# A change to a kernel

A Trainium2 kernel in raw Bass. Each change is traced through the code before it is run; then its result is given, and at the end why.

## The inputs

From the reference program:

~~~python
D_MODEL = 2048
BATCH = 1
SEQ = 256
DEPTH = 1
MIX_WIDTH = D_MODEL // 2
N_BRANCHES = 3
EPS = 1e-6
CHUNK = 128
GM_WIDTH = MIX_WIDTH
GM_GROUP_CH = 128
GM_GROUPS = GM_WIDTH // GM_GROUP_CH
S5_WIDTH = MIX_WIDTH
S5_GROUP_CH = 16
S5_GROUPS = S5_WIDTH // S5_GROUP_CH
S5_STATE = 64
DT_MIN = 1e-3
DT_MAX = 1e-1
SB_WIDTH = MIX_WIDTH
SB_HEAD_DIM = 128
SB_HEADS = SB_WIDTH // SB_HEAD_DIM
SB_BLOCK = 128
PROJ_COLS = 2 * GM_WIDTH + S5_WIDTH + 3 * SB_WIDTH + N_BRANCHES * D_MODEL
D_FF = 4 * D_MODEL
CHUNK_2 = 64
D_A = 768
K_A = 31
POOL_WINDOWS = (2, 4, 8, 16)
N_POOL_GROUPS = 4
POOL_GROUP = 128
D_B = N_POOL_GROUPS * POOL_GROUP
D_C = 768
K_C = 3
D_IN = 2 * D_A + D_B + 3 * D_C
N_BRANCH = 3
D_FF_2 = 4 * D_MODEL
_first_inputs = second_inputs
_narrow_inputs = second_inputs
_drawn_inputs = setup_inputs
def setup_inputs(seed=0):
    out = dict(first_inputs(seed))
    for name, value in second_inputs(seed + 1).items():
        if name != "x":
            out[name + "_2"] = value
    return out
def setup_inputs(seed=0):
    import zlib
    import numpy as np
    out = dict(_drawn_inputs(seed))
    spreads = {}
    factors = {'gm_norm_g': 3.339,
     's5_lambda_re': 64.0,
     's5_lambda_im': 30.184,
     's5_log_dt': 30.168,
     's5_b_re': 42.136,
     's5_b_im': 42.216,
     's5_c_re': 41.984,
     's5_c_im': 41.72,
     's5_b_glu': 29.852}
    for name, (base, spread) in spreads.items():
        noise = np.random.default_rng([zlib.crc32(name.encode()), seed]).standard_normal(out[name].shape)
        drawn = base * np.exp(spread * noise) if base else spread * noise
        out[name] = __import__('jax').numpy.asarray(drawn.astype(out[name].dtype))
    for name, factor in factors.items():
        out[name] = (out[name] * factor).astype(out[name].dtype)
    return out
~~~

## The kernel

This version passes the check below. Parts that the changes do not touch are left out, as marked.

~~~python
from contextlib import ExitStack
import numpy as np
import concourse.bass as bass
from concourse import mybir
F32 = mybir.dt.float32
F32R = mybir.dt.float32r
ALU = mybir.AluOpType
ACT = mybir.ActivationFunctionType
P = 128
D = 2048
L = 256
EPS = 1e-6
NRAW = 4
NSPL = 4
AHEAD = 2
POOL_W = (2, 4, 8, 16)
PI_DOWN = 3.1415925
VECS = ("norm1_g", "norm2_g", "g_mix_2", "g_mlp_2", "gm_b_s", "ln_g_a_2", "ln_b_a_2", "b_dw_a_2", "pool_scale_2", "final_g",
        "s5_d")
NVEC = 118
V_N1, V_N2, V_MIX, V_MLP, V_GB, V_LG, V_LB, V_DB, V_PS, V_FIN, V_SD = 0, 16, 32, 48, 64, 72, 78, 84, 90, 94, 110
def consts():
# ... lines 23 to 35 left out
def build(nc, a, out):
    ctx = ExitStack()
    def sem(name):
        return ctx.enter_context(nc.semaphore(name))
    def sb(name, shape, dt=F32, to=ctx):
        n = int(np.prod(shape[1:]))
        whole = -(-n // 32) * 32
        t = to.enter_context(nc.sbuf_tensor(name, [P, whole], dt))
        names = "abc"[:len(shape) - 1]
        return t[:, 0:n].rearrange(f"p ({' '.join(names)}) -> p {' '.join(names)}", **dict(zip(names, shape[1:])))
    def row(ap, n):
        return ap.rearrange("(a n) -> a n", a=1).to_broadcast([P, n])
# ... lines 48 to 51 left out
    def block(name, w, nk, c0, n=512):
        B[name] = len(plan)
        plan.append((w, nk, c0, n))
    def mlp_blocks(tag, wi, wo):
        for j in range(9):
            if j < 8:
                for b in range(2):
                    block(("h" + tag, j, b), wi, 16, 1024 * j + 512 * b)
            if j > 0:
                for c in range(4):
                    block(("o" + tag, j - 1, c), wo[1024 * (j - 1):1024 * j, :], 8, 512 * c)
# ... lines 63 to 103 left out
    NU = len(units)
    def first(*name):
        return U0[B[name]]
    def last(*name):
        return UE[B[name]]
    GATES = [(g, c) for g, cs in (("ga", range(4)), ("gb", range(3)), ("gc", range(4)), ("gb", (3,)), ("g2b", range(4)),
                                  ("g2c", range(4)), ("g2a", range(4))) for c in cs]
    GN = {g: n for n, g in enumerate(GATES)}
# ... lines 112 to 134 left out
    hid_turned, hid_hi, hid_lo = sem("hidden_turned"), sem("hidden_hi"), sem("hidden_lo")
    ld_hid = sem("ld_hidden")
    za_sig, ua_prod, pads = sem("glu2_sigmoid"), sem("glu2_product"), sem("pads")
    ca_tap, bn, bn_sqrt, ln_done, lg_sig, va_done = (sem("ca_" + n) for n in ("tap", "stats", "sqrt", "norm", "sigmoid", "silu"))
    zc_prod, cc_tap, vc_done = sem("cc_product"), sem("cc_tap"), sem("cc_out")
    pool_hi = sem("pool_hi")
    x5_done, y_out, y_out_a = sem("final_gain"), sem("final_out"), sem("final_out_scalar")
    X = sb("X", [P, 2, D])
    XTH, XTL = sb("XTH", [P, 16, L], F32R), sb("XTL", [P, 16, L], F32R)
    RAW = [sb(f"RAW{i}", [P, 2, 512]) for i in range(NRAW)]
    WH = [sb(f"WH{i}", [P, 2, 512], F32R) for i in range(NSPL)]
    WL = [sb(f"WL{i}", [P, 2, 512], F32R) for i in range(NSPL)]
    pre = ExitStack()
    BS = sb("BS", [P, 2, 1024], to=pre)
    ABT = sb("ABT", [P, 2, 8, P], to=pre)
    pre.close()
    YAH, YAL = sb("YAH", [P, 8, L], F32R), sb("YAL", [P, 8, L], F32R)
    CST = sb("CST", [P, 5 * P])
    VEC = sb("VEC", [P, NVEC])
    DWT = sb("DWT", [P, 6, 34])
    ST = sb("ST", [P, 160])
    GBP = sb("GBP", [P, 2, 512])
    GB = [GBP[:, i, :] for i in range(2)]
    PR = GBP[:, :, :].rearrange("p a n -> p (a n)")[:, 0:768].rearrange("p (k j) -> p k j", j=32)
    JK = sb("JK", [P, 512])
    IDENT, TRI, ONES = CST[:, 0:P], CST[:, P:2 * P], CST[:, 2 * P:3 * P]
    AFTER, BOUND = CST[:, 3 * P:4 * P], CST[:, 4 * P:5 * P]
    ACC = ctx.enter_context(nc.psum_tensor("ACC", [P, 4, 512], F32))
    TB = [ctx.enter_context(nc.psum_tensor(f"TB{i}", [P, 512], F32)) for i in range(4)]
    st_used = [0]
    def stat(n):
        st_used[0] += n
        return ST[:, st_used[0] - n:st_used[0]]
    def sum_stat(n):
        return stat(2 * n).rearrange("p (h c) -> p h c", h=2)
    SUMS = [sum_stat(2 if r == 1 else 4) for r in range(7)]
    TOT, RS = [stat(2) for _ in range(7)], [stat(2) for _ in range(7)]
    R_X0, R_V, R_1, R_2, R_3, R_4, R_5 = range(7)
    SQUARED = (8, 12, 20, 28, 36, 44, 52)
    WIDTH = (D, 1024, D, D, D, D, D)
    R23 = stat(2)
    gain_x2 = stat(16)
    BNS, MV, LRS = [stat(12) for _ in range(2)], [stat(2) for _ in range(2)], [stat(1) for _ in range(2)]
    def rooted_at(r):
        return 3 * r + 3
    one = ExitStack()
    UT = sb("UT", [P, 8, L], to=one)
    GR = sb("GR", [P, 4096], to=one)
    s5 = ExitStack()
    CT = sb("CT", [P, 2, 1024], to=s5)
    CA_ = sb("CAK", [P, 2, 1024], to=s5)
    SS = sb("SS", [P, 2, 32, P], to=s5)
    AP = sb("AP", [P, 3, 32, 8], to=s5)
    A1 = sb("A1", [P, 2, 32], to=s5)
    TMP = sb("TMP", [P, 2, 2, 512], to=s5)
    s5.close()
    QKV = sb("QKV", [P, 2, 3072], to=one)
    QT = sb("QT", [P, 8, L], to=one)
    KT = sb("KT", [P, 8, L], to=one)
    SG = sb("SG", [P, 2, D], to=one)
    BGL = sb("BGL", [P, 1024], to=one)
    one.close()
    VG = GR[:, 0:2048].rearrange("p (a n) -> p a n", a=2)
    WS = GR[:, 2048:3072].rearrange("p (g s) -> p g s", g=8)
    GMG = GR[:, 3072:4096]
    UG = [GR[:, 3072:4096].rearrange("p (a n) -> p a n", a=2), X[:, 1, 0:1024].rearrange("p (a n) -> p a n", a=2)]
    SGA = GR[:, :].rearrange("p (a n) -> p a n", a=2)
    pool = SS[:, :, :, :].rearrange("p a j t -> p (a j t)")
    XS = pool[:, 0:4096].rearrange("p (a n) -> p a n", a=2)
    XST = pool[:, 4096:8192].rearrange("p (k t) -> p k t", k=16)
    BT = X[:, 0, :].rearrange("p (a q s) -> p a q s", a=2, q=8)
    XIN = X[:, 1, :].rearrange("p (a n) -> p a n", a=2)
    UP = X[:, 1, :].rearrange("p (q n) -> p q n", q=8)
    K0 = JK[:, 0:256].rearrange("p (q c) -> p q c", q=8)
    HW = 384
    SCAN = 3 * 29
    ZSb, SPb = QKV[:, 0, 0:4 * HW], QKV[:, 1, 0:4 * HW]
    ABZ = [pool[:, 4096 + 1024 * i:5120 + 1024 * i] for i in range(4)]
    CTV, CAV = ([t[:, i, :].rearrange("p (j c) -> p j c", c=32) for i in range(2)] for t in (CT, CA_))
    m1 = ExitStack()
    YB, HB, XB, HT, YT = {}, {}, {}, {}, {}
    YB["1"] = sb("YBH1", [P, 8, L], F32R, m1), sb("YBL1", [P, 8, L], F32R, m1)
    HB["1"] = [sb(f"HB{i}1", [P, 2, 512], F32, m1) for i in range(2)]
    HT["1"], YT["1"] = sb("HT1", [P, 2, 4, P], F32, m1), sb("YT1", [P, 8, P], F32, m1)
    XB["1"] = sb("XBH1", [P, 16, L], F32R, m1), sb("XBL1", [P, 16, L], F32R, m1)
    m1.close()
    two = ExitStack()
    MG = sb("MG", [P, 2, D], to=two)
    ZA = MG[:, :, :].rearrange("p a n -> p (a n)")[:, 0:3072].rearrange("p (a n) -> p a n", a=2)
    ZB = MG[:, :, :].rearrange("p a n -> p (a n)")[:, 3072:4096].rearrange("p (a n) -> p a n", a=2)
    ZCb = sb("ZCb", [P, 2 * 2304], to=two)
    ZC = ZCb[:, :].rearrange("p (a n) -> p a n", a=2)
    SG2 = ZCb[:, 0:2 * D].rearrange("p (a n) -> p a n", a=2)
    UA = sb("UA", [P, 6, 30 + L], to=two)
    CA = sb("CA", [P, 6, L], to=two)
    VT = sb("VT", [P, 2, 768], to=two)
    PC = sb("PC", [P, 6, 2 + L], to=two)
    GBT = sb("GBT", [P, 6, L], to=two)
    PM = sb("PM", [P, 4, 2, L], to=two)
    PT = sb("PT", [P, 4, L], to=two)
    WG = sb("WG", [P, 4, P], to=two)
    WGC = sb("WGC", [P, 6, L], to=two)
    two.close()
    BG = VT[:, :, :].rearrange("p a n -> p (a n)")
    FG = ZCb[:, 0:D]
    m2 = ExitStack()
    FG2 = sb("FG2", [P, D], F32, m2)
    YB["2"] = sb("YBH2", [P, 8, L], F32R, m2), sb("YBL2", [P, 8, L], F32R, m2)
    HB["2"] = [sb(f"HB{i}2", [P, 2, 512], F32, m2) for i in range(2)]
    HT["2"], YT["2"] = sb("HT2", [P, 2, 4, P], F32, m2), sb("YT2", [P, 8, P], F32, m2)
    XB["2"] = sb("XBH2", [P, 16, L], F32R, m2), sb("XBL2", [P, 16, L], F32R, m2)
    m2.close()
    TBU, used = {}, [0] * 4
    def banks(task, n, of):
        for i in range(n):
            b = of[i % len(of)]
            used[b] += 1
            TBU[task, i] = (b, used[b])
    banks("ab", 4, (0, 1, 2, 3))
    banks("ut", 4, (0, 1, 2, 3))
    for r in range(4):
        banks(("bu", r), 4, (0, 1, 2, 3))
    banks("k0", 1, (0,))
    banks("gm0", 4, (2, 3))
    banks("gm1", 4, (2, 3))
    for n in range(4):
        banks(("y", n), 1, (n,))
    banks("glu", 4, (0, 1, 2, 3))
    banks("at_t", 8, (0, 1, 2, 3))
    for hg in range(2):
        banks(("at_z", hg), 4, (0, 1, 2, 3))
        banks(("at_c", hg), 4, (0, 1, 2, 3))
        banks(("at_o", hg), 2, (0, 1))
    for task in ("m1", "x1"):
        banks(task, 8, (0, 1, 2, 3))
    banks("x2", 8, (0, 1, 2, 3))
    banks("ua", 3, (0, 1))
    for task, n in (("gbt", 3), ("pc", 3), ("pm", 2), ("wg", 2)):
        banks(task, n, (2, 3))
    banks("ca", 4, (0, 1))
    banks("lg", 3, (0, 1))
    for task in ("m2", "x3"):
        banks(task, 8, (0, 1, 2, 3))
    YA0 = {"gm0": 0, "gm1": 2, ("at_o", 0): 4, ("at_o", 1): 6}
    HN = {(tag, j, b): 16 * n + 2 * j + b for n, tag in enumerate("12") for j in range(8) for b in range(2)}
    TX0 = {"m1": 0, "x1": 8, "x2": 16, "m2": 24, "x3": 32}
    PUT0 = {"gt": 0, "yb": 4, "yc2": 8, "ya2": 11}
    before, behind = [[] for _ in range(NU + 1)], [[] for _ in range(NU + 1)]
    def at(task, unit, steps=1, pace=1.0):
        for i in range(steps):
            behind[unit + int(i / pace)].append(task)
    def at_front(task, unit):
        before[unit].append(task)
    at_front("x_split", 0)
    at("x_split", 0, 7)
    at("s5_par", 7, 3)
    at("x_norm", 10, 5)
    at("s5_mat", 14, 8)
    at("ab", 22, 2)
    at("s5_out", 23, 6)
    at("ut", 25)
    for r in range(4):
        at(("bu", r), 27 + r)
    at("s5_out", 29, 6)
    at("k0", 36)
    at("scan", 35, 71, 0.79)
    for n in range(4):
        at(("y", n), 35 + int(71 / 0.79) + n // 2)
    at(("ev", "s5in"), 14)
    at(("ev", "s5in"), 15)
    for name in ("v", "u", "glu"):
        for c in range(2):
            at(("ev", name), last(name, c))
    for c in range(6):
        at(("ev", "qkv"), max(last("qkv", c), 128))
    at("gm_tril", 32)
    at("v_norm", 32, 3)
    at("gm0", 41, 4)
    at("gm1", 49, 4)
    at("s5_gelu", 128)
    at("gt", 129, 4)
    at("glu_gate", 177, 4)
    at("at_t", 181, 8)
    for hg in range(2):
        at(("at_z", hg), 189 + 9 * hg)
        at(("at_s", hg), 190 + 9 * hg, 4)
        at(("at_c", hg), 195 + 9 * hg)
        at(("at_e", hg), 196 + 9 * hg)
        at(("at_o", hg), 197 + 9 * hg)
# ... lines 324 to 328 left out
    for br in ("ba", "bc", "bb", "b2b", "b2c", "b2a"):
        for c in range(4):
            at_front(("branch", br), last(br, c) + (1 if (br, c) in (("bb", 3), ("b2a", 3)) else 2))
    for tag, br, w in (("m1", "bb", "wo1"), ("m2", "b2a", "wo2")):
        for c in range(4):
            at(("turn", tag), last(br, c) + 3, 2)
# ... lines 335 to 371 left out
    x0 = a["x"][0].rearrange("(h p) n -> p h n", p=P)
    o = out[0].rearrange("(h p) n -> h p n", p=P)
    bg1, bg2 = a["b_gate"][0], a["b_gate_2"][0].rearrange("(n d) -> n d", n=3)
    GBIAS = {"ga": bg1[0], "gb": bg1[1], "gc": bg1[2], "g2a": bg2[0], "g2b": bg2[1], "g2c": bg2[2]}
    def evicted(e, *name):
        b = B[name]
        e.wait_ge(acc[b % 2], b // 2 + 1)
    def multiplied(e, *name):
        e.wait_ge(mm, last(*name) + 1)
    def filled(e, *use):
        b, n = TBU[use]
        e.wait_ge(full[b], n)
        return TB[b]
    def emptied(e, *use):
        b, n = TBU[use]
        e.wait_ge(free[b], n)
    def freed(ins, *use):
        ins.then_inc(free[TBU[use][0]], 1)
    def by_tokens(y):
        return y.rearrange("p k (t i) -> p t k i", t=8)
    def run(e, stream, tasks):
        live = {name: make() for name, make in tasks.items()}
        for u in range(NU + 1):
            stream(u, lambda: [next(live[t], None) for t in before[u] if t in live])
            for t in behind[u]:
                if t in live:
                    next(live[t], None)
    blk = ctx.enter_context(nc.Block())
    @blk.sync
    def _(e):
        e.dma_start(VEC[:, :], a["vecs"]).then_inc(ld["vec"], 16)
        early = [(XST[:, 2 * k:2 * k + 2, :], a["x_t"][2 * P * k:2 * P * (k + 1), :].rearrange("(k p) t -> p k t", p=P), ld_xt[k])
                 for k in range(8)]
        early.append((PR[:, 0:3, :], a["s5_p"], ld["s5p"]))
        early += [(XS[:, :, 256 * k:256 * k + 256], x0[:, :, 256 * k:256 * k + 256], ld_x0[k]) for k in range(8)]
        early.append((CST[:, :], a["cst"], ld["cst"]))
        early += [(BS[:, k, :], a["s5_bs"][:, k, :], ld["s5bt"]) for k in range(2)]
        early += [(CT[:, k, :], a["s5_ct"][:, k, :], ld["s5c"]) for k in range(2)]
        early += [(X[:, 0, 512 * k:512 * k + 512], a["s5_bt"][:, 512 * k:512 * k + 512], ld["s5b"]) for k in range(4)]
        early.append((GMG, row(a["gm_norm_g"][0], 1024), ld["gmg"]))
        early += [(WS[:, 4 * k:4 * k + 4, :], a["gm_wt"][:, 4 * k:4 * k + 4, :], ld["gw"]) for k in range(2)]
        early.append((DWT[:, :, :], a["taps"], ld["dw"]))
        for u in range(NU):
            if u < len(early):
                dst, src, landed = early[u]
                e.dma_start(dst, src).then_inc(landed, 16)
            for n, (g, c) in enumerate(GATES):
                if u == first(g, c) + 6:
                    if n >= 2:
                        evicted(e, *GATES[n - 2])
                    else:
                        e.wait_ge(c_done, 6)
                    e.dma_start(GB[n % 2], row(GBIAS[g][512 * c:512 * c + 512], 512)).then_inc(ld_gb[n % 2], 16)
            if u == 132:
                for k in range(4):
                    emptied(e, ("y", k), 0)
                e.dma_start(BGL[:, :], row(a["s5_b_glu"][0], 1024)).then_inc(ld["bgl"], 16)
            if u == first("wo1", 0) + 10:
                filled(e, "m1", 6)
                filled(e, "m1", 7)
                e.dma_start(X[:, :, :], x0).then_inc(ld["x"], 16)
            if u == first("za", 0) + 6:
                multiplied(e, "o1", 7, 3)
                e.dma_start(FG, row(a["final_g"], D)).then_inc(ld["fg"], 16)
                e.dma_start(BG, row(a["b_glu_2"][0], 1536)).then_inc(ld["bglu2"], 16)
                e.dma_start(PM[:, :, :, :], a["pmat"]).then_inc(ld["pm"], 16)
                e.dma_start(WG[:, :, :], a["w_pool_grp_2"][0].rearrange("g c d -> c g d")).then_inc(ld["wgrp"], 16)
            if u == first("h2", 0, 0) + 10:
                filled(e, "m2", 7)
                e.wait_ge(mgv, 16)
                e.dma_start(FG2[:, :], row(a["g_final_2"], D)).then_inc(ld["fg2"], 16)
            for tag, j, q in HN:
                t = u - last("h" + tag, j, q) - 9
                if 0 <= t < 4:
                    hn = HN[tag, j, q]
                    if t == 0:
                        e.wait_ge(hid_turned, hn + 1)
                        if hn > 0:
                            e.wait_ge(hid_lo, hn)
                    for g in range(4):
                        e.dma_start(YT[tag][32 * g:32 * g + 32, :, :].rearrange("p (h t) n -> p h t n", h=2)[:, :, t, :],
                                    HT[tag][32 * t:32 * t + 32, :, g, :]).then_inc(ld_hid, 16)
            b, i = units[u]
            w, nk, c0, n = plan[b]
            if u >= NRAW:
                e.wait_ge(lo, u - NRAW + 1)
            e.dma_start(RAW[u % NRAW][:, :, 0:n], w[2 * i * P:(2 * i + 2) * P, c0:c0 + n].rearrange("(t p) n -> p t n", p=P)
                        ).then_inc(raw[u % NRAW], 16)
        for c in range(2):
            for half in range(2):
                if c == 0 and half == 1:
                    e.wait_ge(y_out_a, 1)
                else:
                    e.wait_ge(y_out, 1 if c == 0 else 2 + half)
                e.dma_start(o[half, :, 1024 * c:1024 * c + 1024], X[:, half, 1024 * c:1024 * c + 1024]).then_inc(stored, 16)
        e.wait_ge(stored, 64)
    @blk.tensor
    def _(e):
        def bank(*use):
            b, n = TBU[use]
            if n > 1:
                e.wait_ge(free[b], n - 1)
            return TB[b], full[b]
        def transposes(t, src, n=2):
            for m in range(n):
                for half in range(2):
                    ins = e.transpose(t[:, m * L + half * P:m * L + half * P + P], src(m, half), IDENT)
            return ins
        def operands(b, i):
            name = [k for k, v in B.items() if v == b][0]
            kind = name[0]
            if kind == "ba" and name[1] == 0:
                emptied(e, f"gm{i // 2}", 2 + i % 2)
            if kind == "bc" and name[1] == 0:
                emptied(e, ("at_o", i // 2), i % 2)
            if kind == "b2b" and name[1] == 0:
                emptied(e, "wg", i)
            if kind in ("glu", "bb", "b2c", "b2a") and name[1] == 0:
                e.wait_ge(put_lo, PUT0[{"glu": "gt", "bb": "yb", "b2c": "yc2", "b2a": "ya2"}[kind]] + i + 1)
            if kind in ("ba", "glu", "bc", "bb", "b2b", "b2c", "b2a"):
                return YAH, YAL
            if kind in ("o1", "o2"):
                j, tag = name[1], kind[1]
                if name[2] == 0 and i % 2 == 0:
                    e.wait_ge(hid_lo, HN[tag, j, i // 2] + 1)
                return YB[tag] if j % 2 else (YAH, YAL)
            if b == 0:
                e.wait_ge(x_lo, 2 * i + 2)
            for block_, task in ((("wo1", 0), "m1"), (("h1", 0, 0), "x1"), (("za", 0), "x2"), (("wo2", 0), "m2"), (("h2", 0, 0), "x3")):
                if name == block_:
                    emptied(e, task, i)
            return XB[kind[1]] if kind in ("h1", "h2") else (XTH, XTL)
        def stream(u, front):
            front()
            if u == NU:
                return
            b, i = units[u]
            w, nk, c0, n = plan[b]
            h, l = WH[u % NSPL], WL[u % NSPL]
            xh, xl = operands(b, i)
            if i == 0 and b >= 2:
                e.wait_ge(acc[b % 2], b // 2)
            e.wait_ge(lo, u + 1)
            for half in range(2):
                for t in range(2):
                    k = 2 * i + t
                    xs = slice(half * P, half * P + P)
                    for m, (p, q) in enumerate(((xh, h), (xh, l), (xl, h))):
                        ins = e.matmul(ACC[:, 2 * (b % 2) + half, 0:n], p[:, k, xs], q[:, t, 0:n],
                                       start=(k == 0 and m == 0), stop=(k == nk - 1 and m == 2))
            ins.then_inc(mm, 1)
        def ut():
            evicted(e, "s5in", 0)
            evicted(e, "s5in", 1)
            e.wait_ge(ld["cst"], 16)
            for k in range(4):
                t, done = bank("ut", k)
                transposes(t, lambda m, half: XIN[:, half, (2 * k + m) * P:(2 * k + m) * P + P]).then_inc(done, 1)
            yield
        def ab():
            e.wait_ge(ab_done, 2)
# ... lines 533 to 580 left out
                def out(lo_, hi_):
                    return slice(m * L + lo_, m * L + hi_)
# ... lines 583 to 613 left out
        def glu_gate():
            for k in range(4):
                if k == 0:
                    e.wait_ge(glu_sig, 2)
                t, done = bank("glu", k)
                transposes(t, lambda m, half: SG[:, half, (2 * k + m) * P:(2 * k + m) * P + P]).then_inc(done, 1)
                yield
# ... lines 621 to 629 left out
        def at_scores(hg):
            emptied(e, "at_t", 7)
            for hh in range(4):
                h = 4 * hg + hh
                t, done = bank(("at_z", hg), hh)
                e.matmul(t[:, 0:L], KT[:, h, 0:P], QT[:, h, :], start=True, stop=True)
                e.matmul(t[:, L:HW], KT[:, h, P:L], QT[:, h, P:L], start=True, stop=True).then_inc(done, 1)
            yield
# ... lines 638 to 660 left out
        def turn(task, src):
            for n in range(8):
                c, k = n // 2, 2 * (n % 2)
                if n % 2 == 0:
                    if task == "m1":
                        e.wait_ge(mgv, 4 + c + 1)
                    elif task == "m2":
                        e.wait_ge(mgv, 12 + c + 1)
                    else:
# ... lines 670 to 673 left out
        def plain_turn(task, src, ready):
            for k in range(3):
                if k == 0:
                    ready()
                t, done = bank(task, k)
                transposes(t, lambda m, half: src[:, half, (2 * k + m) * P:(2 * k + m) * P + P]).then_inc(done, 1)
                yield
# ... lines 681 to 720 left out
        for hg in range(2):
            tasks["at_z", hg] = lambda hg=hg: at_scores(hg)
            tasks["at_c", hg] = lambda hg=hg: at_after(hg)
            tasks["at_o", hg] = lambda hg=hg: at_out(hg)
        for task, src in (("m1", X), ("x1", X), ("x2", X), ("m2", MG), ("x3", X)):
            tasks["turn", task] = lambda task=task, src=src: turn(task, src)
        run(e, stream, tasks)
    @blk.scalar
    def _(e):
        def cut(u):
            b, i = units[u]
            n = plan[b][3]
            e.wait_ge(raw[u % NRAW], 16 * (u // NRAW + 1))
            if u >= NSPL:
                e.wait_ge(mm, u - NSPL + 1)
            e.activation(WH[u % NSPL][:, :, 0:n], RAW[u % NRAW][:, :, 0:n], ACT.Copy).then_inc(hi, 1)
        def stream(u, front):
            if u == 0:
                front()
            for v in range(0 if u == 0 else u + AHEAD, u + AHEAD + 1):
                if v < NU:
                    cut(v)
            if u > 0:
                front()
        squares_n = [0]
        def squares(src, r, c):
            for half in range(2):
                if squares_n[0]:
                    e.wait_ge(squared, squares_n[0])
                squares_n[0] += 1
                e.activation(JK[:, :], src[:, half, 512 * c:512 * c + 512], ACT.Square, accum_out=SUMS[r][:, half, c:c + 1]
                             ).then_inc(squared, 1)
        def root(r):
            e.wait_ge(rooted, 3 * r + 2)
            e.activation(TOT[r], TOT[r], ACT.Sqrt).then_inc(root_sqrt, 1)
        def pair(t, n=2):
            return t[:, 0:n * L].rearrange("p (m t) -> p m t", m=n)
        def x_split():
            e.wait_ge(ld["vec"], 16)
            for s in range(8):
                e.wait_ge(ld_xt[s], 16)
                for k in (2 * s, 2 * s + 1):
                    e.activation(XTH[:, k, :], XST[:, k, :], ACT.Copy, scale=VEC[:, V_N1 + k:V_N1 + k + 1]).then_inc(x_hi, 1)
                yield
        def x_norm():
            for c in range(4):
                e.wait_ge(ld_x0[2 * c], 16)
                e.wait_ge(ld_x0[2 * c + 1], 16)
                squares(XS, R_X0, c)
                yield
            root(R_X0)
            yield
# ... lines 773 to 794 left out
        def v_out():
            out = scaled_out("v", 2, lambda half, c: VG[:, half, 512 * c:512 * c + 512], ACT.Gelu_apprx_tanh, R_X0)
            for c in range(2):
                next(out)
                evicted(e, "v", c)
                squares(VG, R_V, c)
                yield
        def v_norm():
            root(R_V)
            yield
        def u_out():
            out = scaled_out("u", 2, lambda half, c: UG[c][:, half, :], ACT.Gelu_apprx_tanh, R_X0)
            e.wait_ge(vn_done, 2)
            for c in range(2):
                next(out)
                yield
        def ab():
            for k in range(4):
                t = filled(e, "ab", k)
                freed(e.activation(ABT[:, k // 2, 4 * (k % 2):4 * (k % 2) + 4, :], t[:, :].rearrange("p (q s) -> p q s", q=4), ACT.Copy),
                      "ab", k)
                if k % 2:
                    yield
# ... lines 818 to 828 left out
        def s5_bu(r):
            for i in range(4):
                t = filled(e, ("bu", r), i)
                dst = SS[:, :, :, :].rearrange("p a (q i) n -> p q i a n", i=4)[:, 2 * r:2 * r + 2, i]
                freed(e.activation(dst, t[:, :].rearrange("p (q a n) -> p q a n", q=2, a=2), ACT.Copy), ("bu", r), i)
            yield
        def k0():
            e.wait_ge(squared, SQUARED[R_V])
            t = filled(e, "k0", 0)
            freed(e.activation(K0, t[:, 0:256].rearrange("p (q c) -> p q c", q=8), ACT.Copy), "k0", 0)
            yield
        def gm_turn(c):
            yield
            yield
            for k in range(2):
                t = filled(e, f"gm{c}", 2 + k)
                kk = 4 * c + 2 * k
                e.activation(YAH[:, kk:kk + 2, :], pair(t), ACT.Copy).then_inc(ya_hi, 1)
                yield
        def place(task, src, n):
            for k in range(0, n, 2):
                e.activation(YAH[:, k:k + 2, :], src[:, k:k + 2, :], ACT.Copy).then_inc(put_hi, 1)
                yield
        def s5_gelu():
            for n in range(4):
                emptied(e, ("y", n), 0)
            e.activation(UT[:, :, :], UT[:, :, :], ACT.Gelu_apprx_tanh).then_inc(ug_done, 1)
            yield
        def gt():
            e.wait_ge(ug_done, 1)
            multiplied(e, "ba", 3)
            yield from place("gt", UT, 8)
        def glu_out():
            for c in range(2):
                sg = SG[:, :, 512 * c:512 * c + 512]
                evicted(e, "glu", c)
                e.activation(sg, sg, ACT.Sigmoid).then_inc(glu_sig, 1)
                yield
        def at_turn():
            for n in range(8):
                dst, h = (QT, KT)[n // 4], 2 * (n % 4)
                t = filled(e, "at_t", n)
                freed(e.activation(dst[:, h:h + 2, :], pair(t), ACT.Copy), "at_t", n)
                yield
        def at_scores(hg):
            if hg == 1:
                filled(e, ("at_o", 0), 1)
            for hh in range(4):
                t = filled(e, ("at_z", hg), hh)
                freed(e.activation(ZSb[:, hh * HW:hh * HW + HW], t[:, 0:HW], ACT.Copy, scale=128.0 ** -0.5), ("at_z", hg), hh)
            yield
        def at_soft(hg):
            emptied(e, ("at_z", hg), 3)
            e.activation(SPb, ZSb, ACT.Abs).then_inc(at_s, 1)
            yield
            e.wait_ge(at_s, 3 * hg + 1)
            e.activation(SPb, SPb, ACT.Exp, scale=-1.0).then_inc(at_s, 1)
            e.wait_ge(at_s, 3 * hg + 2)
            e.activation(SPb, SPb, ACT.Ln, bias=1.0).then_inc(at_s, 1)
            yield
        def at_exp(hg):
            emptied(e, ("at_c", hg), 3)
            e.activation(ZSb, ZSb, ACT.Exp).then_inc(at_e, 1)
            yield
        def at_out(hg):
            if hg == 0:
                multiplied(e, "glu", 1)
            for hp in range(2):
                t = filled(e, ("at_o", hg), hp)
                k = 4 * hg + 2 * hp
                e.activation(YAH[:, k:k + 2, :], pair(t), ACT.Copy).then_inc(ya_hi, 1)
            yield
        def yb():
            emptied(e, "glu", 3)
            multiplied(e, "bc", 3)
            yield from place("yb", UT, 8)
        def sigmoid(g, SGx):
            cs = [c for h, c in GATES if h == g]
            for c in cs:
                evicted(e, g, c)
                sg = SGx[:, :, 512 * c:512 * c + 512]
                e.activation(sg, sg, ACT.Sigmoid).then_inc(sig, 1)
                yield
        def turn(task, ready, gain, to=XTH):
            for n in range(8):
                if n == 0:
                    ready()
                    if task == "x2":
                        e.wait_ge(gx_done, 1)
                t = filled(e, task, n)
                if gain is None:
                    e.activation(to[:, 2 * n:2 * n + 2, :], pair(t), ACT.Copy).then_inc(tx_hi, 1)
                else:
                    for m in range(2):
                        ins = e.activation(to[:, 2 * n + m, :], t[:, m * L:m * L + L], ACT.Copy, scale=gain[:, 2 * n + m:2 * n + m + 1])
                    ins.then_inc(tx_hi, 1)
                yield
        def res_squares(w, r):
            for c in range(4):
                evicted(e, w, c)
                squares(X, r, c)
                yield
        def root_after(r):
            root(r)
            yield
        def hidden_out(tag, r):
            for j in range(8):
                for b in range(2):
                    hb, bl = HB[tag][b], B["h" + tag, j, b]
                    if j + b == 0:
                        e.wait_ge(rooted, rooted_at(r))
                    if j > 0:
                        e.wait_ge(hid_turned, HN[tag, j - 1, b] + 1)
                    multiplied(e, "h" + tag, j, b)
                    for half in range(2):
                        ins = e.activation(hb[:, half, :], ACC[:, 2 * (bl % 2) + half, :], ACT.Relu, scale=RS[r][:, half:half + 1])
                    ins.then_inc(acc[bl % 2], 1)
                    evicted(e, "h" + tag, j, b)
                    e.activation(hb[:, :, :], hb[:, :, :], ACT.Square).then_inc(hid, 1)
                    yield
        def hidden_split(tag):
            for j in range(8):
                for b in range(2):
                    hn, yh = HN[tag, j, b], YB[tag][0] if j % 2 else YAH
                    if j >= 2:
                        multiplied(e, "o" + tag, j - 2, 3)
                    elif j == 0:
                        multiplied(e, *{"1": ("bb", 3), "2": ("b2a", 3)}[tag])
                    e.wait_ge(ld_hid, 256 * (hn + 1))
                    e.activation(by_tokens(yh[:, 4 * b:4 * b + 4, :]), YT[tag].rearrange("p t (k i) -> p t k i", k=4),
                                 ACT.Copy).then_inc(hid_hi, 1)
                    yield
        def o_squares(tag, r):
            for n in range(28):
                yield
            for c in range(4):
                evicted(e, "o" + tag, 7, c)
                squares(X, r, c)
                yield
        def block1_end():
            yield
            e.wait_ge(xf_done, 2)
            for c in range(4):
                squares(X, R_3, c)
                yield
            root(R_3)
            yield
        def za_out():
            yield
            yield
            evicted(e, "za", 2)
            e.activation(ZA[:, :, 768:1536], ZA[:, :, 768:1536], ACT.Sigmoid).then_inc(za_sig, 1)
            yield
        def plain_turn(task, dst):
            for k in range(3):
                t = filled(e, task, k)
                freed(e.activation(dst[:, 2 * k:2 * k + 2, :], pair(t), ACT.Copy), task, k)
                yield
        def conv_back():
            evicted(e, "za", 2)
            for half in range(2):
                for q, (c0, n) in enumerate(((0, 4), (4, 2))):
                    t = filled(e, "ca", 2 * half + q)
                    freed(e.activation(VT[:, half, c0 * P:(c0 + n) * P], t[:, 0:n * P], ACT.Copy), "ca", 2 * half + q)
                yield
        def norm():
            for half in range(2):
                e.wait_ge(bn, 5 * half + 4)
                e.activation(LRS[half], LRS[half], ACT.Sqrt).then_inc(bn_sqrt, 1)
                yield
                yield
                yield
        def gain_back():
            for k in range(3):
                emptied(e, "lg", k)
                e.activation(UA[:, 2 * k:2 * k + 2, 0:L], CA[:, 2 * k:2 * k + 2, :], ACT.Sigmoid).then_inc(lg_sig, 1)
                yield
        def zc_out():
            e.wait_ge(xf_done, 2)
            for c in range(5):
                b, n = B["zc", c], plan[B["zc", c]][3]
                if c == 0:
                    e.wait_ge(r23_done, 1)
                multiplied(e, "zc", c)
                for half in range(2):
                    ins = e.activation(ZC[:, half, 512 * c:512 * c + n], ACC[:, 2 * (b % 2) + half, 0:n], ACT.Copy,
                                       scale=R23[:, half:half + 1])
                ins.then_inc(acc[b % 2], 1)
                yield
        def zb_out():
            b = B["zb", 0]
            multiplied(e, "zb", 0)
            for half in range(2):
                ins = e.activation(ZB[:, half, :], ACC[:, 2 * (b % 2) + half, :], ACT.Copy, scale=R23[:, half:half + 1])
            ins.then_inc(acc[b % 2], 1)
            yield
        def pool_means():
            for n in range(2):
                t = filled(e, "pm", n)
                freed(e.activation(PT[:, 2 * n:2 * n + 2, :], pair(t), ACT.Copy), "pm", n)
                yield
        def pool_groups():
            multiplied(e, "o1", 6, 3)
            for n in range(2):
                t = filled(e, "wg", n)
                for m in range(2):
                    g = 2 * n + m
                    e.activation(YAH[:, g, :], t[:, m * L:m * L + L], ACT.Copy, scale=VEC[:, V_PS + g:V_PS + g + 1]
                                 ).then_inc(pool_hi, 1)
                yield
        def place_c():
            e.wait_ge(vc_done, 1)
            multiplied(e, "b2b", 3)
            yield from place("yc2", GBT, 6)
        def place_a():
            e.wait_ge(va_done, 3)
            multiplied(e, "b2c", 3)
            yield from place("ya2", CA, 6)
        tasks = {"x_split": x_split, "x_norm": x_norm, "s5_par": s5_par, "ab": ab, "ut": ut, "k0": k0, "v_norm": v_norm, "s5_gelu": s5_gelu, "gt": gt,
# ... lines 1048 to 1050 left out
                 "gm0": lambda: gm_turn(0), "gm1": lambda: gm_turn(1), "at_t": at_turn, "yb": yb,
                 ("turn", "m1"): lambda: turn("m1", lambda: multiplied(e, "gb", 3), None),
                 ("turn", "x1"): lambda: turn("x1", lambda: e.wait_ge(mgv, 8), VEC[:, V_N2:V_N2 + 16], XB["1"][0]),
                 ("turn", "x2"): lambda: turn("x2", lambda: multiplied(e, "wo1", 3), gain_x2),
                 ("turn", "m2"): lambda: turn("m2", lambda: multiplied(e, "g2a", 3), None),
                 ("turn", "x3"): lambda: turn("x3", lambda: e.wait_ge(mgv, 16), VEC[:, V_MLP:V_MLP + 16], XB["2"][0]),
                 ("res", "wo1"): lambda: res_squares("wo1", R_1), ("res", "wo2"): lambda: res_squares("wo2", R_4),
# ... lines 1058 to 1065 left out
        def qkv_out():
            for n in range(4):
                emptied(e, ("y", n), 0)
            yield from scaled_out("qkv", 6, lambda half, c: QKV[:, half, 512 * c:512 * c + 512], ACT.Copy, R_X0)
# ... lines 1070 to 1085 left out
    def _(e):
        def cut(u):
            b, i = units[u]
            n = plan[b][3]
            r, h, l = (t[:, :, 0:n] for t in (RAW[u % NRAW], WH[u % NSPL], WL[u % NSPL]))
            e.wait_ge(hi, u + 1)
            e.tensor_tensor(l, r, h, ALU.subtract).then_inc(lo, 1)
        def stream(u, front):
            if u == 0:
                front()
            for v in range(0 if u == 0 else u + AHEAD, u + AHEAD + 1):
                if v < NU:
                    cut(v)
            if u > 0:
                front()
        def root_sum(r):
            e.wait_ge(squared, SQUARED[r])
            e.tensor_reduce(TOT[r], SUMS[r], mybir.AxisListType.X, ALU.add).then_inc(rooted, 1)
            e.wait_ge(rooted, 3 * r + 1)
            e.tensor_scalar(TOT[r], TOT[r], 1.0 / WIDTH[r], EPS, ALU.mult, ALU.add).then_inc(rooted, 1)
        def root_end(r):
            e.wait_ge(root_sqrt, r + 1)
            e.reciprocal(RS[r], TOT[r]).then_inc(rooted, 1)
        def pair(t, n=2):
            return t[:, 0:n * L].rearrange("p (m t) -> p m t", m=n)
        def x_split():
            for k in range(16):
                e.wait_ge(x_hi, k + 1)
                e.scalar_tensor_tensor(out=XTL[:, k, :], in0=XST[:, k, :], scalar=VEC[:, V_N1 + k:V_N1 + k + 1], in1=XTH[:, k, :],
                                       op0=ALU.mult, op1=ALU.subtract).then_inc(x_lo, 1)
                if k % 2:
                    yield
        def x_norm():
            for _ in range(4):
                yield
            root_sum(R_X0)
            root_end(R_X0)
            yield
        def pr(i):
            return PR[:, i, :]
        def s5_par():
            n = [0]
            def step(ins):
                n[0] += 1
                ins.then_inc(par_v, 1)
            def after(k):
                e.wait_ge(par_v, k)
            MAGIC = 12582912.0
# ... lines 1134 to 1339 left out
        def low_part(dst, h, copied, n, *use):
            t = TB[TBU[use][0]]
            e.wait_ge(copied, n)
            freed(e.tensor_tensor(dst, pair(t), h, ALU.subtract), *use)
        def place(task, src, n):
            for k in range(0, n, 2):
                e.wait_ge(put_hi, PUT0[task] + k // 2 + 1)
                e.tensor_tensor(YAL[:, k:k + 2, :], src[:, k:k + 2, :], YAH[:, k:k + 2, :], ALU.subtract).then_inc(put_lo, 1)
                yield
# ... lines 1349 to 1358 left out
        def glu_gate():
            for k in range(4):
                t = filled(e, "glu", k)
                if k == 0:
                    e.wait_ge(put_lo, PUT0["gt"] + 4)
                freed(e.tensor_tensor(UT[:, 2 * k:2 * k + 2, :], UT[:, 2 * k:2 * k + 2, :], pair(t), ALU.mult), "glu", k)
                yield
# ... lines 1366 to 1376 left out
        def at_weights(hg):
            e.wait_ge(at_k, 2 * hg + 2)
            for hh in range(4):
                t = filled(e, ("at_c", hg), hh)
                zs = ZSb[:, hh * HW:hh * HW + HW]
                freed(e.tensor_tensor(zs, zs, t[:, 0:HW], ALU.subtract), ("at_c", hg), hh)
            yield
        def at_out(hg):
            for hp in range(2):
                k = 4 * hg + 2 * hp
                low_part(YAL[:, k:k + 2, :], YAH[:, k:k + 2, :], ya_hi, YA0["at_o", hg] + hp + 1, ("at_o", hg), hp)
            yield
# ... lines 1389 to 1400 left out
                    e.wait_ge(mgv, 8 + c + 1)
                e.wait_ge(ld_gb[n % 2], 16 * (n // 2 + 1))
                multiplied(e, g, c)
                for half in range(2):
                    ins = e.scalar_tensor_tensor(out=SGx[:, half, 512 * c:512 * c + 512], in0=ACC[:, 2 * (b % 2) + half, :],
                                                 scalar=rs[:, half:half + 1], in1=GB[n % 2], op0=ALU.mult, op1=ALU.add)
                ins.then_inc(acc[b % 2], 1)
                yield
        def branch_first(br, g, SGx, M):
            for c in range(4):
                b, cs = B[br, c], slice(512 * c, 512 * c + 512)
                if br == "ba" and c == 0:
                    for i in range(4):
                        filled(e, ("bu", 3), i)
                if br == "b2b" and c == 0:
                    filled(e, "ua", 2)
                    filled(e, "pm", 1)
                e.wait_ge(sig, GN[g, c] + 1)
                multiplied(e, br, c)
                e.tensor_tensor(M[:, :, cs], ACC[:, 2 * (b % 2):2 * (b % 2) + 2, :], SGx[:, :, cs], ALU.mult).then_inc(acc[b % 2], 1)
                yield
        def branch_next(br, g, SGx, M, merged):
            for c in range(4):
                b, cs = B[br, c], slice(512 * c, 512 * c + 512)
                e.wait_ge(sig, GN[g, c] + 1)
                multiplied(e, br, c)
                e.tensor_tensor(SGx[:, :, cs], ACC[:, 2 * (b % 2):2 * (b % 2) + 2, :], SGx[:, :, cs], ALU.mult
                                ).then_inc(acc[b % 2], 1)
                evicted(e, br, c)
                if merged % 8:
                    e.wait_ge(mgv, merged - 4 + c + 1)
                e.tensor_tensor(M[:, :, cs], M[:, :, cs], SGx[:, :, cs], ALU.add).then_inc(mgv, 1)
                yield
        def turn(task, gain, to=(XTH, XTL)):
            for n in range(8):
                if gain is None:
                    low_part(to[1][:, 2 * n:2 * n + 2, :], to[0][:, 2 * n:2 * n + 2, :], tx_hi, TX0[task] + n + 1, task, n)
                else:
                    t = TB[TBU[task, n][0]]
                    e.wait_ge(tx_hi, TX0[task] + n + 1)
                    for m in range(2):
                        k = 2 * n + m
                        ins = e.scalar_tensor_tensor(out=to[1][:, k, :], in0=t[:, m * L:m * L + L], scalar=gain[:, k:k + 1],
                                                     in1=to[0][:, k, :], op0=ALU.mult, op1=ALU.subtract)
                    freed(ins, task, n)
                yield
        def residual(name, c):
            b, xv = B[name], X[:, :, 512 * c:512 * c + 512]
            multiplied(e, *name)
            e.tensor_tensor(xv, xv, ACC[:, 2 * (b % 2):2 * (b % 2) + 2, :], ALU.add).then_inc(acc[b % 2], 1)
        def res_out(w):
            if w == "wo1":
                e.wait_ge(ld["x"], 16)
            for c in range(4):
                residual((w, c), c)
                yield
        def root_after(r):
            root_sum(r)
            root_end(r)
            yield
        def o_out(tag):
            for j in range(8):
                for c in range(4):
                    residual(("o" + tag, j, c), c)
                    if tag == "2" and j == 7 and c < 2:
                        e.wait_ge(squared, SQUARED[R_4] + 2 * c + 2)
                        evicted(e, "o2", 7, c)
                        if c == 0:
                            e.wait_ge(ld["fg2"], 16)
                        cs = slice(512 * c, 512 * c + 512)
                        for half in range(2):
                            e.tensor_tensor(X[:, half, cs], X[:, half, cs], FG2[:, cs], ALU.mult).then_inc(x5_done, 1)
                    yield
        def hidden_turn(tag):
            for j in range(8):
                for b in range(2):
                    hn = HN[tag, j, b]
                    e.wait_ge(hid, hn + 1)
                    if hn > 0:
                        e.wait_ge(ld_hid, 256 * hn)
                    for half in range(2):
                        ins = e.transpose(HT[tag][:, half, :, :].rearrange("p g (k i) -> p k g i", k=4),
                                          HB[tag][b][:, half, :].rearrange("p (k g i) -> p k g i", k=4, g=4))
                    ins.then_inc(hid_turned, 1)
                    yield
        def hidden_split(tag):
            for j in range(8):
                for b in range(2):
                    hn = HN[tag, j, b]
                    yh, yl = YB[tag] if j % 2 else (YAH, YAL)
                    s = slice(4 * b, 4 * b + 4)
                    e.wait_ge(hid_hi, hn + 1)
                    e.tensor_tensor(by_tokens(yl[:, s, :]), YT[tag].rearrange("p t (k i) -> p t k i", k=4), by_tokens(yh[:, s, :]),
                                    ALU.subtract).then_inc(hid_lo, 1)
                    yield
        def block1_end():
            e.wait_ge(ld["fg"], 16)
            e.wait_ge(rooted, rooted_at(R_2))
            filled(e, "x2", 6)
            filled(e, "x2", 7)
            for half in range(2):
                e.scalar_tensor_tensor(out=X[:, half, :], in0=X[:, half, :], scalar=RS[R_2][:, half:half + 1], in1=FG,
                                       op0=ALU.mult, op1=ALU.mult).then_inc(xf_done, 1)
            yield
            for _ in range(4):
                yield
            root_sum(R_3)
            root_end(R_3)
            e.wait_ge(rooted, rooted_at(R_3))
            e.tensor_tensor(R23, RS[R_3], RS[R_2], ALU.mult).then_inc(r23_done, 1)
            yield
        def za_out():
            e.wait_ge(ld["bglu2"], 16)
            e.wait_ge(r23_done, 1)
            for c in range(3):
                b = B["za", c]
                multiplied(e, "za", c)
                for half in range(2):
                    ins = e.scalar_tensor_tensor(out=ZA[:, half, 512 * c:512 * c + 512], in0=ACC[:, 2 * (b % 2) + half, :],
                                                 scalar=R23[:, half:half + 1], in1=BG[:, 512 * c:512 * c + 512],
                                                 op0=ALU.mult, op1=ALU.add)
                ins.then_inc(acc[b % 2], 1)
                yield
            yield from za_product()
        def za_product():
            e.wait_ge(za_sig, 1)
            e.tensor_tensor(ZA[:, :, 0:768], ZA[:, :, 0:768], ZA[:, :, 768:1536], ALU.mult).then_inc(ua_prod, 1)
            yield
        def zc_out():
            for _ in range(4):
                yield
            for c in range(1, 5):
                evicted(e, "zc", c)
            e.tensor_tensor(ZC[:, :, 768:1536], ZC[:, :, 768:1536], ZC[:, :, 1536:2304], ALU.mult).then_inc(zc_prod, 1)
            yield
        def conv_c_out():
            e.wait_ge(cc_tap, 18)
            emptied(e, "gbt", 2)
            emptied(e, "gbt", 1)
            e.tensor_tensor(GBT[:, :, :], GBT[:, :, :], WGC[:, :, :], ALU.mult).then_inc(vc_done, 1)
            yield
        def taps():
            e.wait_ge(ld["dw"], 16)
            e.wait_ge(pads, 2)
            for k in range(3):
                emptied(e, "ua", k)
            for k in range(31):
                for c in range(6):
                    tap = DWT[:, c, k:k + 1]
                    if k == 0:
                        e.tensor_scalar(CA[:, c, :], UA[:, c, 0:L], tap, VEC[:, V_DB + c:V_DB + c + 1], ALU.mult, ALU.add
                                        ).then_inc(ca_tap, 1)
                    else:
                        e.wait_ge(ca_tap, 6 * (k - 1) + c + 1)
                        e.scalar_tensor_tensor(out=CA[:, c, :], in0=UA[:, c, k:k + L], scalar=tap, in1=CA[:, c, :],
                                               op0=ALU.mult, op1=ALU.add).then_inc(ca_tap, 1)
                    if c % 2:
                        yield
        def norm():
            for half in range(2):
                emptied(e, "ca", 2 * half)
                emptied(e, "ca", 2 * half + 1)
# ... lines 1563 to 1613 left out
        tasks = {"x_split": x_split, "x_norm": x_norm, "s5_par": s5_par, "s5_mat": s5_mat, "s5_out": s5_out, "scan": s5_scan, "v_norm": v_norm,
# ... lines 1615 to 1621 left out
                 ("branch", "b2a"): lambda: branch_next("b2a", "g2a", SG2, MG, 12),
                 ("turn", "m1"): lambda: turn("m1", None), ("turn", "x1"): lambda: turn("x1", VEC[:, V_N2:V_N2 + 16], XB["1"]),
                 ("turn", "x2"): lambda: turn("x2", gain_x2), ("turn", "m2"): lambda: turn("m2", None),
                 ("turn", "x3"): lambda: turn("x3", VEC[:, V_MLP:V_MLP + 16], XB["2"]),
                 ("res", "wo1"): lambda: res_out("wo1"), ("res", "wo2"): lambda: res_out("wo2"),
# ... lines 1627 to 1648 left out
        for half in range(2):
# ... lines 1650 to 1654 left out
        def stream(u, front):
            front()
        def gm_tril():
            e.wait_ge(ld["gw"], 32)
            e.affine_select(out=WS, in_=WS, compare_op=ALU.is_ge, fill=0.0, base=0, pattern=[[0, 8], [1, P]],
                            channel_multiplier=-1).then_inc(ws_done, 1)
            yield
        def pad():
            multiplied(e, "o1", 7, 3)
            e.memset(UA[:, :, 0:30], 0.0).then_inc(pads, 1)
            e.memset(PC[:, :, 0:2], 0.0).then_inc(pads, 1)
            yield
# ... lines 1667 to 1669 left out
_INS = ["x", "w_in", "b_gate", "gm_norm_g", "s5_w_glu", "s5_b_glu", "w_branch", "w_out",
# ... lines 1671 to 1697 left out
def kernel(**inputs):
# ... lines 1699 to 1706 left out
    for name in _INS + list(placed):
        v = _np.ascontiguousarray(placed[name] if name in placed else inputs[name])
        arrays[f"in_{name}_dram"] = v
        aps[name] = nc.dram_tensor(f"in_{name}_dram", v.shape, _mybir.dt.from_np(v.dtype), kind="ExternalInput").ap()
    out = nc.dram_tensor("out_0_dram", (1, L, D), F32, kind="ExternalOutput").ap()
# ... lines 1712 to 1715 left out
~~~

## The check

Each version is built for the chip and then run in the instruction-level simulator with its race detector on. The run must end, and the outputs must be finite and agree with the reference within bounds. A version can fail by a data race, a semaphore race, a deadlock, NaN or inf, wrong values, a read of memory that it has not written, or a refusal by the build. The simulator fills memory that was never written with NaN and refuses most reads of bytes that still belong to an earlier tile. The race detector takes semaphore waits and drains, with what follows from them, as order. Queue order serves between TensorE's matmuls and transposes, except in the row-tile case below; on another engine it does not order a compute instruction's write after an earlier compute instruction's read, whatever the distance. It also counts as data races, when nothing orders them, two engines on one PSUM bank and 32-partition quadrant, reads included; two matmuls from different row tiles of one tiling mode into one bank and quadrant; and two Pool instructions in which different Q7 cores both read or both write the same 16 partitions, the cores being counted from each operand's start partition. A wait on an engine's compute instruction covers its earlier compute instructions. Most reads of SBUF or PSUM bytes last written under another tensor's name are refused, padding included.

## Change 1, to the kernel above

~~~diff
--- before.py
+++ after.py
@@ -448,9 +448,7 @@
                         e.wait_ge(hid_turned, hn + 1)
                         if hn > 0:
                             e.wait_ge(hid_lo, hn)
-                    for g in range(4):
-                        e.dma_start(YT[tag][32 * g:32 * g + 32, :, :].rearrange("p (h t) n -> p h t n", h=2)[:, :, t, :],
-                                    HT[tag][32 * t:32 * t + 32, :, g, :]).then_inc(ld_hid, 16)
+                    e.dma_start(YT[tag][:, 2 * t:2 * t + 2, :], HT[tag][32 * t:32 * t + 32, :, :, :].rearrange("j g h n -> j g h n")).then_inc(ld_hid, 16)
             b, i = units[u]
             w, nk, c0, n = plan[b]
             if u >= NRAW:
~~~

### Trace

1. The diff has one hunk, in the sync stream's loop over `HN`. The removed loop made four copies per `t`, each from `HT[tag][32 * t:32 * t + 32, :, g, :]` into partitions `32 * g:32 * g + 32` of `YT[tag]`, each with `.then_inc(ld_hid, 16)`. The new line makes one copy per `t`, from `HT[tag][32 * t:32 * t + 32, :, :, :]` into `YT[tag][:, 2 * t:2 * t + 2, :]`, with one `.then_inc(ld_hid, 16)`. It touches HT, YT and `ld_hid`. No other line is altered.

2. Shapes first. `HT` is `[P, 2, 4, P]`, so the source slice is [32, 2, 4, 128], which is 32,768 elements. The `rearrange("j g h n -> j g h n")` is an identity. The destination is [128, 2, 128], also 32,768 elements. The last index reaches 2·3+2 = 8, the size of YT's second dim, so nothing leaves the tile. Element counts agree but ranks differ, 4 against 3. Does the builder refuse that? No printed line settles it, and the Trainium skill does not say. Its DMA page mentions copies whose two sides' dims are split differently, so unequal shapes are not in themselves foreign to the hardware. Both sides take partitions from dim 0. This stays an open risk.

3. Is the placement the same? Before, with `"p (h t) n -> p h t n"` and h=2, HT element (32t+j, h, g, n) went to YT partition 32g+j, slot 4h+t. Now, matching elements in linear order, source offset 512h+128g+n within row j meets partition 4j+2h+g//2, slot 2t+g%2. Take t=1, j=5, h=1, g=2: the old target was partition 69, slot 5; the new one is partition 23, slot 2. So the hidden activations would be permuted, and `by_tokens(...)` in `hidden_split` would hand them wrongly to the second MLP matmul. That would be wrong values if the run ever got there.

4. Now the counts. One `hn` runs `0 <= t < 4`, four trips. Before: 4 trips × 4 copies × 16 = 256. Now: 4 × 16 = 64. The DMA page of the Trainium skill has a completion deliver its full increment to the semaphore, 16 here, whatever number of engines carries the data; a larger copy adds no more. No other printed line increments `ld_hid`.

5. Who waits on it? The scalar engine's `hidden_split` has `e.wait_ge(ld_hid, 256 * (hn + 1))`; the vector engine's `hidden_turn` has `e.wait_ge(ld_hid, 256 * hn)` for hn > 0. Both constants are untouched by the diff.

6. First trip, hn=0 (tag "1", j=0, b=0). Vector waits `hid >= 1`, skips the `ld_hid` wait, transposes and makes `hid_turned` 1. Sync at t=0 waits `hid_turned >= 1`, which is met, and over four units issues four copies. `ld_hid` climbs to 64. Scalar's `hidden_split` for hn=0 needs 256 and stops.

7. Second trip, hn=1 (j=0, b=1). Vector waits `hid >= 2`, then `ld_hid >= 256` against 64. It cannot pass, so `hid_turned` stays at 1. Sync for hn=1, t=0 needs `e.wait_ge(hid_turned, hn + 1)`, that is 2, before issuing any copy of hn=1. It also needs `hid_lo >= 1`, which follows `hid_hi`, which scalar raises only after its own wait for 256.

8. Could later copies make up the difference? Reaching 256 takes four hn's copies, hn 0 to 3, but sync issues in stream order and those of hn=1 already sit behind `hid_turned >= 2`. The cycle is closed: vector awaits sync's copies, and sync awaits vector's transpose. A middle value, hn=16, would need 4096 against a possible 1024, and the last, hn=31, would need 8192 from scalar against a whole-kernel total of 2048.

9. Could another stream be released? Vector, once stopped, issues no more `cut(v)`, so `lo` freezes. The tensor engine then stops on `e.wait_ge(lo, u + 1)` and sync's weight loads on `e.wait_ge(lo, u - NRAW + 1)`. Nothing raises `ld_hid` from elsewhere.

10. Does a race come earlier? The new copies keep sync's waits on `hid_turned` and `hid_lo`; the four copies of hn=0 write disjoint slots 0–1, 2–3, 4–5, 6–7 and read disjoint partition ranges. None arises before the stall.

11. Weighing: the stall at hn=1 is certain on every schedule and precedes any use of the misplaced values. A build refusal over the unequal ranks is possible but not shown by any printed line. The forecast is that the version hangs on `ld_hid`.

Verdict before the run: it deadlocks (chance of passing: 1 in 100).

### Result

The version deadlocked.

~~~text
DeadlockException: Deadlock detected!
simulate(): machine quiescent with 54 timeline(s) still parked — deadlock:
  core 0 I-18266: parked on SemWait { wait: SyncWait { sync_type: semaphore, id: 186, ant_name: Some("ld_hidden"), wait_mode: sem_ge_imm, wait_value: Some(256), wait_reg: None }, receive_overhead_ns: 8 }
  core 0 I-22234: parked on SemWait { wait: SyncWait { sync_type: semaphore, id: 186, ant_name: Some("ld_hidden"), wait_mode: sem_ge_imm, wait_value: Some(256), wait_reg: None }, receive_overhead_ns: 7 }
  core 0 I-24717: parked on SemWait { wait: SyncWait { sync_type: semaphore, id: 106, ant_name: Some("unit_matmul"), wait_mode: sem_ge_imm, wait_value: Some(536), wait_reg: None }, receive_overhead_ns: 35 }
[cut]
~~~

## Trying a fix

Steps 4, 6 and 7 found this: the two `ld_hidden` waits for 256 match a count of 64; the `unit_matmul` wait and the cut remainder belong to other waits. Step 3's misplacement lies behind it. Counts and layouts must both follow the single copy, as mended here.

~~~diff
--- before.py
+++ after.py
@@ -216,5 +216,5 @@
     YB["1"] = sb("YBH1", [P, 8, L], F32R, m1), sb("YBL1", [P, 8, L], F32R, m1)
     HB["1"] = [sb(f"HB{i}1", [P, 2, 512], F32, m1) for i in range(2)]
-    HT["1"], YT["1"] = sb("HT1", [P, 2, 4, P], F32, m1), sb("YT1", [P, 8, P], F32, m1)
+    HT["1"], YT["1"] = sb("HT1", [P, 4, L], F32, m1), sb("YT1", [P, 4, L], F32, m1)
     XB["1"] = sb("XBH1", [P, 16, L], F32R, m1), sb("XBL1", [P, 16, L], F32R, m1)
     m1.close()
@@ -242,5 +242,5 @@
     YB["2"] = sb("YBH2", [P, 8, L], F32R, m2), sb("YBL2", [P, 8, L], F32R, m2)
     HB["2"] = [sb(f"HB{i}2", [P, 2, 512], F32, m2) for i in range(2)]
-    HT["2"], YT["2"] = sb("HT2", [P, 2, 4, P], F32, m2), sb("YT2", [P, 8, P], F32, m2)
+    HT["2"], YT["2"] = sb("HT2", [P, 4, L], F32, m2), sb("YT2", [P, 4, L], F32, m2)
     XB["2"] = sb("XBH2", [P, 16, L], F32R, m2), sb("XBL2", [P, 16, L], F32R, m2)
     m2.close()
@@ -389,5 +389,5 @@
         ins.then_inc(free[TBU[use][0]], 1)
     def by_tokens(y):
-        return y.rearrange("p k (t i) -> p t k i", t=8)
+        return y.rearrange("p k n -> p (k n)").rearrange("p (c t i) -> p c t i", c=8, t=4)
     def run(e, stream, tasks):
         live = {name: make() for name, make in tasks.items()}
@@ -449,5 +449,5 @@
                         if hn > 0:
                             e.wait_ge(hid_lo, hn)
-                    e.dma_start(YT[tag][:, 2 * t:2 * t + 2, :], HT[tag][32 * t:32 * t + 32, :, :, :].rearrange("j g h n -> j g h n")).then_inc(ld_hid, 16)
+                    e.dma_start(YT[tag][:, t, :], HT[tag][32 * t:32 * t + 32, :, :]).then_inc(ld_hid, 16)
             b, i = units[u]
             w, nk, c0, n = plan[b]
@@ -940,5 +940,7 @@
                     multiplied(e, "h" + tag, j, b)
                     for half in range(2):
-                        ins = e.activation(hb[:, half, :], ACC[:, 2 * (bl % 2) + half, :], ACT.Relu, scale=RS[r][:, half:half + 1])
+                        ins = e.activation(hb[:, half, :].rearrange("p (k g i) -> p k i g", k=4, g=4),
+                                           ACC[:, 2 * (bl % 2) + half, :].rearrange("p (k i g) -> p k i g", k=4, g=4),
+                                           ACT.Relu, scale=RS[r][:, half:half + 1])
                     ins.then_inc(acc[bl % 2], 1)
                     evicted(e, "h" + tag, j, b)
@@ -953,6 +955,6 @@
                     elif j == 0:
                         multiplied(e, *{"1": ("bb", 3), "2": ("b2a", 3)}[tag])
-                    e.wait_ge(ld_hid, 256 * (hn + 1))
-                    e.activation(by_tokens(yh[:, 4 * b:4 * b + 4, :]), YT[tag].rearrange("p t (k i) -> p t k i", k=4),
+                    e.wait_ge(ld_hid, 64 * (hn + 1))
+                    e.activation(by_tokens(yh[:, 4 * b:4 * b + 4, :]), YT[tag].rearrange("p t (c i) -> p c t i", c=8),
                                  ACT.Copy).then_inc(hid_hi, 1)
                     yield
@@ -1476,7 +1478,7 @@
                     e.wait_ge(hid, hn + 1)
                     if hn > 0:
-                        e.wait_ge(ld_hid, 256 * hn)
+                        e.wait_ge(ld_hid, 64 * hn)
                     for half in range(2):
-                        ins = e.transpose(HT[tag][:, half, :, :].rearrange("p g (k i) -> p k g i", k=4),
+                        ins = e.transpose(HT[tag].rearrange("p g (k h i) -> p h k g i", k=4, h=2)[:, half, :, :, :],
                                           HB[tag][b][:, half, :].rearrange("p (k g i) -> p k g i", k=4, g=4))
                     ins.then_inc(hid_turned, 1)
@@ -1489,5 +1491,5 @@
                     s = slice(4 * b, 4 * b + 4)
                     e.wait_ge(hid_hi, hn + 1)
-                    e.tensor_tensor(by_tokens(yl[:, s, :]), YT[tag].rearrange("p t (k i) -> p t k i", k=4), by_tokens(yh[:, s, :]),
+                    e.tensor_tensor(by_tokens(yl[:, s, :]), YT[tag].rearrange("p t (c i) -> p c t i", c=8), by_tokens(yh[:, s, :]),
                                     ALU.subtract).then_inc(hid_lo, 1)
                     yield
~~~

Four copies of 16 now meet waits in steps of 64. The Relu output is reordered so that block (k, g) holds hidden column 128k+4j+g; its transpose then lands on partition 4j+g, where the copy's linear order puts it. The 256-element rows hold k, half, token and `by_tokens` restores token order. Tile sizes stay. The risks are a refused view of these patterns, or a left-out use of `by_tokens`; both look smaller than the evidence for the mapping. Chance of passing: 83 in 100.

The patched version passed the check.

The pass confirms that four copies of 16 meet waits in steps of 64, and that the reordered Relu output and the new views give right values; no hunk was tested alone, and the patched version was not run on a chip. The patch cures the fault and keeps the change's one copy per `t`. No other printed line raises or awaits `ld_hid`. What the cut part of the message waits on is not shown, so the words above on the cut remainder were a guess. That nothing left out uses `by_tokens` otherwise was a guess.

## Why change 1 failed

The rule comes from the code's arithmetic, with the DMA page of the Trainium skill: a copy's completion delivers its increment, 16 here, once, however much data it carries. Before the change, four copies per `t` made the total that the waits name. The same instructions would wait for ever on a chip (not run).

The trace in hindsight. The forecast was right. Steps 4 to 8 decided it, and their figures hold: 1024 against 4096 at hn=16, and 2048 against 8192 at hn=31. The result settles step 2's doubt: the build took the unequal ranks, since the simulator ran the program. Step 3's misplacement, partition 23, slot 2 against partition 69, slot 5, was real by the code, but the misplaced values were never read. The patched version does not have it.

To carry over. When several DMAs that raise one semaphore are merged, recount the increments per trip and compare them with every wait's constant. Then trace each element's partition and slot through the merged copy in linear order.
